# A change to a kernel

A Trainium2 kernel in Tile. Each change is traced through the code before it is run; then its result is given, and at the end why.

## The inputs

From the reference program:

~~~python
D_MODEL = 1024
BATCH = 1
SEQ = 2048
DEPTH = 1
GRID_W = 64
CTX_LEN = 256
N_MIXERS = 2
N_A_LAYERS = (DEPTH + N_MIXERS - 1) // N_MIXERS
N_B_LAYERS = DEPTH // N_MIXERS
EPS = 1e-6
HG_EXPAND = 128
HG_HEADS = D_MODEL // HG_EXPAND
HG_DK = HG_EXPAND
HG_DV = D_MODEL // HG_HEADS
HG_F = HG_HEADS * HG_DK
CHUNK = 64
D_RNN = D_MODEL
LRU_BLOCKS = 4
LRU_BW = D_RNN // LRU_BLOCKS
LRU_CONV_W = 4
LRU_C = 8.0
D_FF = 2816
FFN_CONV_W = 3
kernel_name = "hybrid_hgrn2_rglru_convffn_prefix_dit"
_drawn_inputs = setup_inputs
def setup_inputs(seed: int = 0) -> dict:
    key = jax.random.key(seed)
    ks = iter(jax.random.split(key, 32))
    nrm = lambda shape, s: jax.random.normal(next(ks), shape, jnp.float32) * s
    D = D_MODEL
    a0 = jax.random.uniform(next(ks), (N_B_LAYERS, 2, D_RNN), jnp.float32, 0.9, 0.999)
    sig = a0 ** (1.0 / LRU_C)
    lam = jnp.log(sig) - jnp.log1p(-sig)
    return {
        "x": nrm((BATCH, SEQ, D), 1.0),
        "c": nrm((BATCH, D), 1.0),
        "ctx": nrm((BATCH, CTX_LEN, D), 1.0),
        "c_ctx": nrm((D,), 1.0),
        "w_ada": nrm((DEPTH, D, 6 * D), D ** -0.5),
        "b_ada": nrm((DEPTH, 6 * D), 0.02),
        "norm_g": 1.0 + nrm((DEPTH, 2, D), 0.02),
        "hg_w_in": nrm((N_A_LAYERS, D, 5 * D), D ** -0.5),
        "hg_lb_logits": nrm((N_A_LAYERS + 1, 2, HG_F), 0.1),
        "hg_gnorm": 1.0 + nrm((N_A_LAYERS, HG_DV), 0.02),
        "hg_w_out": nrm((N_A_LAYERS, D, D), D ** -0.5),
        "lru_w_in": nrm((N_B_LAYERS, D, 2 * D_RNN), D ** -0.5),
        "lru_conv_w": nrm((N_B_LAYERS, LRU_CONV_W, D_RNN), LRU_CONV_W ** -0.5),
        "lru_conv_b": nrm((N_B_LAYERS, D_RNN), 0.02),
        "lru_wa": nrm((N_B_LAYERS, 2, LRU_BLOCKS, LRU_BW, LRU_BW), LRU_BW ** -0.5),
        "lru_ba": nrm((N_B_LAYERS, 2, D_RNN), 0.02),
        "lru_wx": nrm((N_B_LAYERS, 2, LRU_BLOCKS, LRU_BW, LRU_BW), LRU_BW ** -0.5),
        "lru_bx": nrm((N_B_LAYERS, 2, D_RNN), 0.02),
        "lru_lambda": lam,
        "lru_w_out": nrm((N_B_LAYERS, D_RNN, D), D_RNN ** -0.5),
        "ffn_w_up": nrm((DEPTH, D, 2 * D_FF), D ** -0.5),
        "ffn_conv_w": nrm((DEPTH, FFN_CONV_W, 2 * D_FF), FFN_CONV_W ** -0.5),
        "ffn_conv_b": nrm((DEPTH, 2 * D_FF), 0.02),
        "ffn_w_down": nrm((DEPTH, D_FF, D), D_FF ** -0.5),
        "final_g": 1.0 + nrm((D,), 0.02),
    }
def setup_inputs(seed=0):
    import zlib
    import numpy as np
    out = dict(_drawn_inputs(seed))
    spreads = {}
    factors = {'ctx': 8.0,
     'c_ctx': 6.804,
     'norm_g': 3.368,
     'hg_lb_logits': 8.0,
     'hg_gnorm': 4.748,
     'ffn_conv_b': 5.261,
     'final_g': 2.82}
    for name, (base, spread) in spreads.items():
        noise = np.random.default_rng([zlib.crc32(name.encode()), seed]).standard_normal(out[name].shape)
        drawn = base * np.exp(spread * noise) if base else spread * noise
        out[name] = __import__('jax').numpy.asarray(drawn.astype(out[name].dtype))
    for name, factor in factors.items():
        out[name] = (out[name] * factor).astype(out[name].dtype)
    return out
~~~

## The kernel

This version passes the check below. Parts that the changes do not touch are left out, as marked.

~~~python
import heapq
import numpy as np
from contextlib import ExitStack, contextmanager
import concourse.bass as bass
import concourse.tile as tile
import concourse.bacc as bacc
from concourse import mybir
from concourse.bass_utils import run_bass_kernel_spmd
F32 = mybir.dt.float32
F32R = mybir.dt.float32r
BF16 = mybir.dt.bfloat16
U32 = mybir.dt.uint32
AF = mybir.ActivationFunctionType
OP = mybir.AluOpType
AX = mybir.AxisListType
PSUM = bass.MemoryType.PSUM
DRAM = bass.MemoryType.DRAM
D = 1024
T = 2048
TC = 256
NH = 8
KT = 8
NT = T // 128
# ... lines 24 to 26 left out
HALF = T // 2
HT = NT // 2
HJ = HT // 2
# ... lines 30 to 32 left out
UT = 4
NS = 4 * UT
SEG = 33
def body(ctx, tc, a, out):
    nc = tc.nc
    pe, act, dve, pool, sp = nc.tensor, nc.scalar, nc.vector, nc.gpsimd, nc.sync
    cst = ctx.enter_context(tc.tile_pool(name="cst", bufs=1))
# ... lines 40 to 45 stand in the diff
    ident = cst.tile([128, 128], F32, name="ident")
    pool.memset(ident, 1.0)
    pool.affine_select(out=ident, in_=ident, pattern=[[-1, 128]], compare_op=OP.is_equal,
                       fill=0.0, base=0, channel_multiplier=1)
    def small(name, shape=(128, 8), dt=F32):
        return cst.tile(list(shape), dt, name=name)
    mhalf = small("mhalf")
    pool.memset(mhalf, -0.5)
    def rms_scale(dst, ss, n, width):
        dve.tensor_scalar(dst, ss, 1.0 / width, EPS, OP.mult, OP.add)
        pool.tensor_tensor(dst, dst, mhalf[:, 0:n], OP.pow)
    def split(h, l, src):
        i = act.activation(h, src, AF.Copy)
        j = dve.tensor_tensor(l, src, h.bitcast(F32), OP.subtract)
        return i.ins, j.ins
# ... lines 61 to 69 left out
    decb = small("decb", (128, NH, NT))
    def pool_(stack, name, bufs=1, **kw):
        return stack.enter_context(tc.tile_pool(name=name, bufs=bufs, reuse_waits="tile", **kw))
    def is_late(h, t):
        return h == NH - 1 and t == NT - 1
    def normalize(xt, junk, stp, on_act=False):
        ss = stp.tile([128, 1], F32, name="ss", tag="ss", bufs=2)
        rs = stp.tile([128, 1], F32, name="rs", tag="rs", bufs=2)
        act.activation(junk, xt, AF.Square, accum_out=ss)
        rms_scale(rs, ss, 1, D)
        if on_act:
            act.activation(xt, xt, AF.Copy, scale=rs)
        else:
            dve.tensor_scalar(xt, xt, rs, None, OP.mult)
    def transpose_mod(xt, hm, g, psp, A, B, tag, bufs, on_act):
        tp = psp.tile([128, 4, 128], F32, name="tp", tag=tag, bufs=bufs)
        for j in range(4):
            k = g * 4 + j
            pe.transpose(tp[:, j, :], xt[:, k * 128:(k + 1) * 128], ident)
        for j in range(4):
            k = g * 4 + j
            if on_act:
                act.activation(hm[:, k, :], tp[:, j, :], AF.Identity, bias=B[:, k:k + 1],
                               scale=A[:, k:k + 1])
            else:
                dve.tensor_scalar(hm[:, k, :], tp[:, j, :], A[:, k:k + 1], B[:, k:k + 1],
                                  OP.mult, OP.add)
    ch = ctx.enter_context(ExitStack())
    rawp = pool_(ch, "rawp", 2)
# ... lines 99 to 104 stand in the diff
    fix = pool_(c1, "fix")
    gp = pool_(c1, "gp", 2)
    xp = pool_(c1, "xp")
    def place(i, shape, dt, name):
        return hp.tile(shape, dt, name=name, tag=f"place{i}", bufs=1)
    TOK = [128, UT, 2, 4, 128]
    tok = {}
    tok_d = [[dr.tile(TOK, F32, name=f"tok{u}{kh}") for kh in range(2)] for u in range(2)]
    cxt = hq.tile([128, 2, 2, 2, 4, 128], F32R, name="cxt", tag="cxt", bufs=1)
    def block(u, kh):
        if (u, kh) not in tok:
# ... lines 116 to 122 stand in the diff
        src, r = (a["x"], t) if t >= 0 else (a["ctx"], t + 2)
        sp.dma_start(xt, src[r * 128:(r + 1) * 128])
    def load_w(h, ty):
        raw = rawp.tile([128, D], F32, name="raw", tag="raw")
        sp.dma_start(raw, a["w_in"][h, ty])
        w = wp.tile([128, 2, KT, 128], F32R, name="w", tag="w")
        split(w[:, 0], w[:, 1], raw.rearrange("p (k n) -> p k n", k=KT))
        return w
    def new_hm():
        return xp.tile([128, KT, 128], F32, name="hm", tag="hm", bufs=1)
    def load_x(xt, t, hm):
        x_tile(xt, t)
        normalize(xt, hm.rearrange("p k n -> p (k n)"), gp, on_act=True)
    HEAD0 = (2, 1, 3, 0)
# ... lines 137 to 144 stand in the diff
            for j, t in enumerate(ts):
                pe.transpose(tp[:, i, j], staged[t][:, k * 128:(k + 1) * 128], ident)
    def modulated(hm, tp, k, m, on_act):
        if on_act:
            return act.activation(hm, tp, AF.Identity, bias=B1[m][:, k:k + 1], scale=A1[m][:, k:k + 1])
        return dve.tensor_scalar(hm, tp, A1[m][:, k:k + 1], B1[m][:, k:k + 1], OP.mult, OP.add)
    with ExitStack() as c0:
        p0s = pool_(c0, "p0s", space=PSUM)
        silv = sil.rearrange("p (two k) -> p k two", two=2)
        silp = gp.tile([128, KT, 32], F32, name="silp", tag="kt", bufs=2)
        tps = [p0s.tile([128, 2, 2, 128], F32, name="tp", tag=f"tp{g}", bufs=1) for g in range(2)]
        mp = p0s.tile([128, 512], F32, name="mps")
# ... lines 157 to 163 stand in the diff
        def raw_w(ty):
            raw = rawp.tile([128, D], F32, name="raw", tag="raw")
            sp.dma_start(raw, a["w_in"][0, ty])
            return raw
        head0 = {}
        def split_head0(ty, raw):
            head0[ty] = w = wp.tile([128, 2, KT, 128], F32R, name="w", tag="w")
            return split(w[:, 0], w[:, 1], raw.rearrange("p (k n) -> p k n", k=KT))
# ... lines 172 to 176 left out
        dve.tensor_tensor(sil, sil, vec[:, V_C:V_C + 16], OP.mult)
        dve.tensor_copy(silp[:, :, 0:2], silv)
        for k in range(2, KT):
# ... lines 180 to 182 left out
            ada_load(act if k == KT - 1 else sp, k, 1)
# ... lines 184 to 186 left out
        for t in (-2, -1):
            normalize(staged[t], junk, gp)
        late_junk = place(2, [128, D], F32, "junk")
        for k in range(KT):
            for c in range(4):
                n = 2 * k + c // 2
                pe.matmul(mp[32 * c:32 * c + 32], silp[:, k],
                          ada[n // 4][:, n % 4, c % 2 * 512:(c % 2 + 1) * 512],
                          start=k == 0, stop=k == KT - 1, skip_group_check=True)
        m2 = gp.tile([128, 512], F32, name="m2", tag="q", bufs=2)
        act.activation(m2, mp, AF.Copy)
        for j in range(4):
            pe.transpose(mt[:, j], m2[:, j * 128:(j + 1) * 128], ident)
# ... lines 200 to 209 left out
        hmc = [gp.tile([128, 2, 2, 128], F32, name="hm", tag="gv"[g % 2], bufs=2) for g in range(4)]
# ... lines 211 to 227 left out
        with behind_of(made):
            for t in (0, 1):
                normalize(staged[t], late_junk, gp)
            split_head0(3, head_raw[3])
            for t in (2, 3):
                normalize(staged[t], late_junk, gp)
        l0, l1 = vec[:, V_LB:V_LB + 16], vec[:, V_LB + 16:V_LB + 32]
        lbw = gp.tile([128, 2, 128], F32, name="lbw", tag="so", bufs=2)
# ... lines 236 to 243 left out
        dve.tensor_tensor(mx, e2[:, 0], e2[:, 1], OP.add)
        dve.reciprocal(mx, mx)
        dve.tensor_tensor(lb, e2[:, 0], mx, OP.mult)
        dve.tensor_tensor(oml, e2[:, 1], mx, OP.mult)
    def gate_row(g, i, bias_col, p=rawp):
        sp.dma_start(g, m_rows[i].to_broadcast([128, D]))
        b = p.tile([128, D], F32, name="raw", tag="raw")
        sp.dma_start(b, a["b_ada"][:, bias_col:bias_col + D].to_broadcast([128, D]))
        dve.tensor_tensor(g, g, b, OP.add)
    wos = {}
    def w_out_part(v, k):
        i = 2 * (k // 4) + (v == "l")
        if i not in wos:
# ... lines 257 to 263 stand in the diff
        for hs in q4s:
            oi = oi_tile()
            for j in range(4):
                h = hs.start + j
                pe.matmul(oi[:, j], kq[:, 1, h], Sb[:, h], start=True, stop=True)
            ois.append(oi)
        for hs, oi in zip(q4s, ois):
            o = o_[:, hs]
            dve.tensor_tensor(o, o, oi, OP.add)
# ... lines 273 to 286 stand in the diff
            act.activation(o_[:, h], o_[:, h], AF.Copy, scale=rs[:, h:h + 1])
    def heads_turn(o_, g_, gh, gl, tp_tile):
        for hs in q4s:
            tp = tp_tile()
            for j in range(4):
                pe.transpose(tp[:, j], o_[:, hs.start + j], ident)
            dve.tensor_tensor(tp, tp, g_[:, hs], OP.mult)
            split(gh[:, hs], gl[:, hs], tp)
    first_out = []
    def mixer_scan():
        ps = pool_(c1, "ps", space=PSUM)
# ... lines 298 to 312 left out
        masks = [m.bitcast(U32).to_broadcast([128, UT, 128]) for m in (mb, mf)]
        scs = [ps.tile([128, UT, 128], F32, name=f"sc{d}", tag=f"sc{d}", bufs=1)
# ... lines 315 to 329 left out
        clock = [0]
        agenda = []
        def at(when, f):
            heapq.heappush(agenda, (when, len(asked), f))
            asked.append(when)
# ... lines 335 to 355 left out
        def make_tok(t):
            got = []
            def load():
                got.append(xp.tile([128, D], F32, name="xt", tag="xt", bufs=1))
# ... lines 360 to 366 left out
        def unit_tok(u, k):
            tp = ps.tile([128, 1, UT, 128], F32, name="tp", tag=places[k % 3], bufs=1)
            turn_tok(tp, range(UT * u, UT * u + UT), (k,))
            hm = gp.tile([128, UT, 128], F32, name="hm", tag="g", bufs=2)
# ... lines 371 to 385 left out
        def factors(h, u, t0, q):
# ... lines 387 to 394 left out
            def mid(name, shape=(2, NS, 32), bufs=2):
                return gp.tile([128, *shape], F32, name=name, tag=name, bufs=bufs)
# ... lines 397 to 435 left out
            qi = mid("qi")
# ... lines 437 to 448 left out
            dve.tensor_tensor(halves(qp, 1), halves(qp, 1), halves(rt, 1), OP.mult)
            kd = mid("kd", bufs=1)
            scaled(kd, ke, TBf[:, 0:4:3])
            dve.tensor_tensor(halves(ke, 0), halves(ke, 0), halves(rt, 0), OP.mult)
            return kd, sd, ke, qp, qi, qm, km
        def turned(kd, s0, n):
            tr = ps.tile([128, n, 2, 128], F32, name="tr", tag="tr")
            for i in range(n):
                for d in range(2):
                    pe.transpose(tr[:, i, d], kd[:, d, 4 * (s0 + i):4 * (s0 + i) + 4], ident)
            kt = gp.tile([128, 2, 2, 128], F32, name="kt", tag="kt", bufs=2)
            act.activation(kt[:, 0:n], tr, AF.Copy)
            return kt
        def values(z, n):
            vt = gp.tile([128, UT, 128], F32, name="vt", tag="vt", bufs=1)
            act.activation(vt[:, 0:n], z, AF.Copy)
            v = gp.tile([128, UT, 128], F32, name="v", tag="v", bufs=2)
            def turn():
                tr = ps.tile([128, n, 128], F32, name="tr", tag="tr")
                for i in range(n):
                    pe.transpose(tr[:, i], vt[:, i], ident)
                act.activation(v[:, 0:n], tr, AF.Copy)
            return v, turn
        def context_state(h, kd, sd, v):
            kt = turned(kd, 0, 2)
            kv = ps.tile([128, 2, 2, 128], F32, name="kv", tag="kv")
            for s in range(2):
                for d in range(2):
                    pe.matmul(kv[:, d, s], kt[:, s, d], v[:, s], start=True, stop=True)
            kb = gp.tile([128, 2, 128], F32, name="kb", tag="sk", bufs=2)
            act.activation(kb, kv[:, 0], AF.Copy)
            dve.tensor_copy(Sf[:, h], kv[:, 1, 0])
            dve.scalar_tensor_tensor(Sf[:, h], Sf[:, h], sd[:, 1, 1:2], kv[:, 1, 1],
# ... lines 482 to 487 stand in the diff
            at_ = gp.tile([128, UT, 128], F32, name="at", tag="at", bufs=2)
            q_ = act if h == NH - 1 and t0 == NT - UT else sp
            def scores():
                def score(d, s, k, kc, q, qc):
                    pe.matmul(scs[d][32 * kc:32 * kc + 32, s, 32 * qc.start:32 * qc.stop], k, q,
                              start=True, stop=True, skip_group_check=True)
                kts.append(turned(kd, 0, 2))
                for s in range(UT):
                    for j in range(4):
                        qc = slice(2 - j // 2 * 2, 4 - j // 2 * 2)
                        score(0, s, km[:, s, j], j, qm[:, s, qc], qc)
                    for d in range(2):
                        for j in range(4):
                            qc = slice(j // 2 * 2, j // 2 * 2 + 2) if j % 2 == 1 - d \
                                else slice(j, j + 1)
                            score(d, s, ke[:, d, 4 * s + j], j,
                                  qp[:, d, 4 * s + qc.start:4 * s + qc.stop], qc)
                kts.append(turned(kd, 2, 2))
                for d in range(2):
                    dve.copy_predicated(ABs[d], masks[d], scs[d])
                dve.tensor_tensor(at_, *ABs, OP.add)
            def stepped(p):
                if p == 0:
# ... lines 511 to 551 stand in the diff
            def second():
                outputs(0)
                stepped(1)
            return scores, (vs.append, lambda: stepped(0), second, lambda: outputs(1))
# ... lines 556 to 562 stand in the diff
        spare = []
        def spare_raw():
            if not spare:
                spare.extend([hq.tile([128, 4, D], F32, name="spare", tag="cxt", bufs=1), 0])
            spare[1] += 1
            return spare[0][:, (spare[1] - 1) % 4]
        ones = small("ones", (128, 1))
        pool.memset(ones, 1.0)
        def ada_rest():
            for i in range(4):
                acc_ = xp.tile([128, D], F32, name="acc", tag="xt", bufs=1)
                c = (2 + i) * D
                for k in range(KT):
                    raw = spare_raw()
                    sp.dma_start(raw, a["w_ada"][k * 128:(k + 1) * 128, c:c + D])
                    if k == 0:
                        dve.tensor_scalar(acc_, raw, sil[:, k:k + 1], None, OP.mult)
                    else:
                        dve.scalar_tensor_tensor(acc_, raw, sil[:, k:k + 1], acc_, OP.mult, OP.add)
                    if k < KT - 1:
                        yield
                row = spare_raw()[0:1]
                for n in range(2):
                    z = ps.tile([1, 512], F32, name="z", tag="pj", bufs=3)
                    pe.matmul(z, ones, acc_[:, n * 512:(n + 1) * 512], start=True, stop=True)
                    act.activation(row[:, n * 512:(n + 1) * 512], z, AF.Copy)
                sp.dma_start(m_rows[i], row)
# ... lines 590 to 625 stand in the diff
            def weight(ty):
                if ty not in w:
                    w[ty] = load_w(h, ty)
                return w[ty]
            t0 = [HT * g, HT * g + UT]
            first = g == h == 0
            made, vs, qs = {}, {}, {}
            if g == 0:
                for d in range(2):
                    gates(d, h, None, project(weight(2 - d), None))
                ckd, csd = factors(h, None, None, None)
                if first:
                    made_tok = []
                    for k in range(3):
                        at(clock[0] + 2 * k, lambda k=k: made_tok.append(unit_tok(0, k)))
                cv, turn = values(project(weight(3), None), 2)
                at(clock[0] + 2, turn)
                at(clock[0] + 6, lambda: context_state(h, ckd, csd, cv))
            def gate(u):
                for d in range(2):
                    gates(d, h, u, project(weight(2 - d), u))
            def query(u, after):
                q = swish(project(weight(0), u), "q")
                scores, made[u] = unit_steps(h, t0[u], factors(h, u, t0[u], q))
                at(clock[0] + after, scores)
            def value(u, after):
                v, turn = values(project(weight(3), u), UT)
                made[u][0](v)
                at(clock[0] + 2, turn)
                if after:
                    finish(u, after)
            def finish(u, after):
                for f, dt in zip(made[u][1:], after):
                    at(clock[0] + dt, f)
            def out_gate(u):
                keep_gate(h, t0[u], swish(project(weight(4), u), "g"))
            if first:
                zs = [ps.tile([128, UT, 128], F32, name="z", tag="pj", bufs=3) for _ in range(2)]
                def more(t):
                    with behind_of(made_tok[-1]):
                        normalize(staged[t], late_junk, gp)
                for i in range(UT):
                    at(clock[0] + 1 + 2 * i, lambda i=i: more(UT + i))
                for k in range(KT):
                    at(clock[0] + 10 + 2 * k, lambda k=k: unit_tok(1, k))
                for k in range(KT):
                    for d, z in enumerate(zs):
                        step(z, weight(2 - d), block(0, k // 4), k)
                    if k + 3 < KT:
                        made_tok.append(unit_tok(0, k + 3))
                    if k == 3:
                        split_head0(0, head_raw[0])
                for d, z in enumerate(zs):
# ... lines 679 to 685 left out
                out_gate(0)
                out_gate(1)
                return
            gate(0)
            query(0, 16)
# ... lines 691 to 704 stand in the diff
            out_gate(1)
        for g in range(2):
            for h in range(NH):
                if g == 0 and 2 <= h < 6:
                    for n in range(2):
                        for i, f in enumerate(make_tok(HT + 2 * (h - 2) + n)):
                            at(clock[0] + 8 + 44 * n + 8 * i, f)
                if g == 1 and h == 0:
                    for u in range(2):
# ... lines 714 to 730 stand in the diff
    sh2, sc2 = small("sh2"), small("sc2")
    def mrow_T(i):
        return m_rows[i].rearrange("o (k p) -> p (o k)", p=128)
    sp.dma_start(sh2, mrow_T(1))
    sp.dma_start(sc2, mrow_T(2))
    dve.tensor_tensor(B2, sh2, vec[:, V_BA + 24:V_BA + 32], OP.add)
    dve.tensor_tensor(A2, sc2, vec[:, V_BA + 32:V_BA + 40], OP.add)
    dve.scalar_tensor_tensor(A2, A2, 1.0, vec[:, V_NG + 8:V_NG + 16], OP.add, OP.mult)
# ... lines 739 to 742 left out
    rhs_d = [{n: dr.tile(RH, F32, name=f"rhs{h}{n}") for n in RIGHT} for h in range(2)]
    NC = NFF // 2
    m_d = [[dr.tile([128, NC, HT, 128], F32, name=f"m{i}{k}") for k in range(2)] for i in range(2)]
    t_d = [[dr.tile([128, 512], F32, name=f"t{i}{c}") for c in range(NC)] for i in range(2)]
    h2s = ctx.enter_context(ExitStack())
    h2p = pool_(h2s, "h2p", side="right")
# ... lines 749 to 761 left out
    def split_w(p, src, tag, bufs):
        w = p.tile([128, 2, 4, 128], F32R, name="w", tag=tag, bufs=bufs)
        split(w[:, 0], w[:, 1], src)
# ... lines 765 to 770 left out
    kqs2 = qp.tile([128, 2, 2, NH, 128], F32, name="kq", tag="kq", bufs=1)
# ... lines 772 to 790 left out
    class Pair:
# ... lines 792 to 801 left out
        def sums_in_place(self):
# ... lines 803 to 805 left out
            act.activation(v["A11"], v["S1"], AF.Copy)
            self.src = {"S3": v["A21"], "S4": v["A12"], "S1": v["A11"], "A22": v["A22"]}
        def split(self, n, w=None):
            if n in self.w:
                return
            if n == "S3" and n not in self.src:
                s3 = self.src["A21"]
                pool.tensor_tensor(s3, self.src["A11"], s3, OP.subtract)
                self.src[n] = s3
            if n == "S4" and n not in self.src:
                s2 = self.src["S2"]
                pool.tensor_tensor(s2, self.src["A12"], s2, OP.subtract)
                self.src[n] = s2
            if w is None:
                w = wp.tile([128, 2, 4, 128], F32R, name="w", tag="w", bufs=RING)
            split(w[:, 0], w[:, 1], self.src[n])
            self.w[n] = w
    begun, behind = [], []
    first = [Pair(1, q) for q in range(2)]
    def mixer_out(c3):
        wn = pool_(c3, "wn", 2)
        wk = pool_(c3, "wk", 2)
        ps = pool_(c3, "ps2", 2, space=PSUM)
        def load_stash(i, n, t):
            v = kqs2[:, t % 2] if i == 0 else ogs2[:, i - 2:i - 2 + n, t % 2]
            sp.dma_start(v, stash[t][:, i:i + n])
        def outs(t):
            return ogs2[:, 0, t % 2]
        def gates(t):
            return ogs2[:, 1, t % 2]
        def heads(t, between=()):
            if t:
# ... lines 838 to 844 stand in the diff
                       lambda: ps.tile([128, 4, 128], F32, name="tp", tag="tr", bufs=4))
            return gh, gl
        def residual(n, lat, gh, gl, between={}):
            cs = slice(n * 512, (n + 1) * 512)
            y = ps.tile([128, 512], F32, name="y", tag="y")
            for k in range(KT):
                pe.matmul(y, gh[:, k], w_out_part("h", k)[:, cs], start=k == 0, stop=False)
                pe.matmul(y, gh[:, k], w_out_part("l", k)[:, cs], start=False, stop=False)
                pe.matmul(y, gl[:, k], w_out_part("h", k)[:, cs], start=False, stop=k == KT - 1)
                if k in between:
                    between[k]()
            dve.tensor_tensor(lat[:, cs], lat[:, cs], y, OP.add)
        def norm_steps(lat, xn):
            ss = wn.tile([128, 1], F32, name="ss", tag="ss")
            rs = wn.tile([128, 1], F32, name="rs", tag="rs")
            act.activation(xn, lat, AF.Square, accum_out=ss)
            return (lambda: rms_scale(rs, ss, 1, D),
                    lambda: None,
                    lambda: dve.tensor_scalar(xn, lat, rs, None, OP.mult))
        odd, last_put = [], []
        def put(n, t, src):
            half, j = t // HT, t % HT // 2
            if half == 1 and n in EARLY:
                split(rhs[n][:, j, 0], rhs[n][:, j, 1], src)
                return
            if t:
                w = split_w(rawp, src, "raw", 2)
                (sp if t > 1 else act).dma_start(rhs_d[half][n][:, j], w.bitcast(F32))
                return
            w = last_put.pop(0)
            split(w[:, 0], w[:, 1], src)
            act.dma_start(rhs_d[half][n][:, j], w.bitcast(F32))
        def norm2(t, xn, on_act=True):
            hm = wn.tile([128, KT, 128], F32, name="hm", tag="hm", bufs=3)
            for g in range(2):
# ... lines 880 to 886 stand in the diff
                odd.append(hm)
                return
            hm1 = odd.pop()
            a1, b1 = hm1[:, 0:4], hm1[:, 4:8]
            dve.tensor_tensor(a1, a1, a, OP.subtract)
            dve.tensor_tensor(b1, b1, a1, OP.subtract)
            put("B11", t, a)
            put("B21", t, b)
            put("T1", t, a1)
            put("T2", t, b1)
# ... lines 897 to 903 stand in the diff
        def load_lat(t):
            lat = wn.tile([128, D], F32, name="lat", tag="lat")
            sp.dma_start(lat, a["x"][t * 128:(t + 1) * 128])
            return lat
        def turn():
            gs.append(heads_T(t - 1))
            if t > 1:
                load_stash(3, 1, t - 2)
            if t > 2:
                load_stash(2, 1, t - 3)
        next_lat = load_lat(NT - 1)
        for t in range(NT - 1, -1, -1):
            lat = next_lat
            steps = ()
            if prev is not None:
                xn = wn.tile([128, D], F32, name="xn", tag="xn", bufs=1)
                steps = norm_steps(prev, xn)
            if 1 < t < NT - 1:
                heads(t - 2, steps)
            else:
                for f in steps:
                    f()
            if t:
# ... lines 927 to 936 stand in the diff
                    p.load()
            if t == 0:
                for q, p in enumerate(first):
                    p.split("A11", hp.tile([128, 2, 4, 128], F32R, name="w", tag=("Sf", "Sb")[q],
                                           bufs=1))
                norm2(1, xn)
# ... lines 943 to 948 stand in the diff
            if prev is not None and t:
                norm2(t + 1, xn)
            sp.dma_start(lat_d[t], lat)
            prev = lat
        xn = wn.tile([128, D], F32, name="xn", tag="xn", bufs=1)
# ... lines 954 to 957 left out
        last_put.extend([pl[1][:, i] for i in (2, 3)] + [pl[2][:, i] for i in range(3)])
        for q, p in enumerate(first):
            p.split("A12", pl[0][:, q])
        for q, p in enumerate(first):
            p.sums(dve, *[pl[1][:, q, i].bitcast(F32) for i in range(2)])
        for q, p in enumerate(first):
            p.split("S2", pl[0][:, 2 + q])
        al = []
        for q, p in enumerate(first):
            z = ps.tile([128, HJ, 128], F32, name="z", tag="y")
            acc_mm(z, p.w.pop("A11"), rhs["B11"], True)
            u2 = h2p.tile([128, HJ, 128], F32, name="u2", tag="u2", bufs=2)
            act.activation(u2, z, AF.Copy)
            al.append((z, u2))
        for q, p in enumerate(first):
            z, u2 = al[q]
            acc_mm(z, p.w.pop("A12"), rhs["B21"], False)
            ug = u_tile(h2p, "g")
            act.activation(cols(ug, 0), z, AF.Copy)
            begun.append((u2, ug))
            if q == 0:
                behind.append(tc.cur_priority)
                norm2(0, xn)
        for q, p in enumerate(first):
            u2, _ = begun[q]
            z = ps.tile([128, HJ, 128], F32, name="z", tag="oi")
# ... lines 984 to 989 left out
    wp = pool_(ctx, "wp")
    fa, fr, fp = [ctx.enter_context(ExitStack()) for _ in range(3)]
    rp = pool_(fr, "rp", side="right")
    wk = pool_(fa, "wka", 2)
    ps = pool_(fp, "psa", 2, space=PSUM)
# ... lines 995 to 1162 left out
    ps = pool_(fb, "psb", 8, space=PSUM)
# ... lines 1164 to 1174 left out
    st = {}
    def left_raw():
        return wk.tile([128, HALF], F32, name="lr", tag="lr", bufs=4)
# ... lines 1178 to 1214 left out
        raw = []
# ... lines 1216 to 1242 left out
    def residual2(t, dh, v):
        cs = slice(dh * 512, (dh + 1) * 512)
        lat = wk.tile([128, 512], F32, name="latd", tag="latd", bufs=3)
# ... lines 1246 to 1250 left out
        act.activation(sq, v, AF.Square, accum_out=sums[:, dh, t:t + 1])
    def finish(t, vs):
        ss = wk.tile([128, 1], F32, name="ssf", tag="ssf", bufs=2)
        rs = wk.tile([128, 1], F32, name="rsf", tag="rsf", bufs=2)
# ... lines 1255 to 1308 left out
    for s in range(N):
        ph, c = divmod(s, NC)
        if s == 4:
# ... lines 1312 to 1314 left out
            wk = pool_(fb, "wkb")
# ... lines 1316 to 1385 left out
~~~

## The check

Each version is built for the chip and then run in the instruction-level simulator with its race detector on. The run must end, and the outputs must be finite and agree with the reference within bounds. A version can fail by a data race, a semaphore race, a deadlock, NaN or inf, wrong values, a read of memory that it has not written, or a refusal by the build. The simulator fills memory that was never written with NaN and refuses most reads of bytes that still belong to an earlier tile. Tile gives a tile its slot at its first write; tiles of one tag take their slots in the order in which the code first writes them, while other ready work may be reordered; a deadlock over slots is found when the kernel is built.

## Change 1, to the kernel above

~~~diff
--- before.py
+++ after.py
@@ -40,6 +40,7 @@
     dr = ctx.enter_context(tc.tile_pool(name="dr", bufs=1, space=DRAM))
     m_rows = [dr.tile([1, D], F32, name=f"m_row{i}") for i in range(4)]
     stash = [dr.tile([128, 4, NH, 128], F32, name=f"stash{i}") for i in range(NT)]
+    wsc_d = [dr.tile([128, D], F32, name=f"wsc{k}") for k in range(KT)]
     lat_d = [dr.tile([128, D], F32, name=f"lat{i}") for i in range(NT)]
     vec = cst.tile([128, V_N], F32, name="vec")
     sp.dma_start(vec, a["vecs"])
@@ -99,6 +100,7 @@
     hp = pool_(ch, "hp")
     Sf = hp.tile([128, NH, 128], F32, name="Sf", tag="Sf", bufs=1)
     Sb = hp.tile([128, NH, 128], F32, name="Sb", tag="Sb", bufs=1)
+    lp = pool_(ch, "lp")
     c1 = ctx.enter_context(ExitStack())
     wp = pool_(c1, "wp", 4)
     hq = pool_(c1, "hq")
@@ -116,7 +118,7 @@
             tok[u, kh] = place(2 * u + kh, TOK, F32R, "tok")
         return tok[u, kh]
     def put_tok(hm, t, kh):
-        b = xp.tile([128, 2, 4, 128], F32R, name="stg", tag="stg", bufs=1)
+        b = lp.tile([128, 2, 4, 128], F32R, name="stg", tag="stg", bufs=1)
         split(b[:, 0], b[:, 1], hm[:, 4 * kh:4 * kh + 4])
         sp.dma_start(tok_d[t // UT - 2][kh][:, t % UT], b.bitcast(F32))
     def x_tile(xt, t):
@@ -137,8 +139,8 @@
     staged = {}
     def stage(t):
         tag = ("ke", "ke", "qp", "qp", "qi", "qi", "xt", "hm", "stg", "raw")[t + 2]
-        p = {"xt": xp, "hm": xp, "stg": xp, "raw": rawp}.get(tag, gp)
-        staged[t] = p.tile([128, D], F32, name="x0", tag=tag, bufs=1 if p is xp else 2)
+        p = {"xt": xp, "hm": xp, "stg": lp, "raw": rawp}.get(tag, gp)
+        staged[t] = p.tile([128, D], F32, name="x0", tag=tag, bufs=1 if p in (xp, lp) else 2)
         x_tile(staged[t], t)
     def turn_tok(tp, ts, ks):
         for i, k in enumerate(ks):
@@ -157,7 +159,7 @@
         mt = p0s.tile([128, 4, 128], F32, name="mt")
         tps += [p0s.tile([128, 2, 2, 128], F32, name="tp", tag=f"tp{g}", bufs=1) for g in (2, 3)]
         ada = [place(i, [128, 4, D], F32, "wada") for i in range(4)]
-        junk = xp.tile([128, D], F32, name="junk", tag="stg", bufs=1)
+        junk = lp.tile([128, D], F32, name="junk", tag="stg", bufs=1)
         def ada_load(q, k, i):
             n = 2 * k + i
             q.dma_start(ada[n // 4][:, n % 4], a["w_ada"][k * 128:(k + 1) * 128, i * D:(i + 1) * D])
@@ -257,7 +259,7 @@
             wos[i] = place(i, [128, 4, D], F32R, "wo")
         return wos[i][:, k % 4]
     q4s = [slice(q4 * 4, (q4 + 1) * 4) for q4 in range(2)]
-    def heads_core(kq, o_, t, oi_tile, small_tile, between=()):
+    def heads_core(kq, o_, t, oi_tile, small_tile, between=(), urgent=False):
         between = list(between)
         ss, rs = small_tile("ss8"), small_tile("rs8")
         ois = []
@@ -273,14 +275,18 @@
             if between:
                 between.pop(0)()
             act.activation(oi, o, AF.Square)
-        for h in range(NH):
-            dve.scalar_tensor_tensor(Sb[:, h], Sb[:, h], decb[:, h, t:t + 1],
-                                     kq[:, 0, h], OP.mult, OP.add)
+        def forward(hs):
+            for h in hs:
+                dve.scalar_tensor_tensor(Sb[:, h], Sb[:, h], decb[:, h, t:t + 1],
+                                         kq[:, 0, h], OP.mult, OP.add)
+        forward(range(0, 4) if urgent else range(NH))
         for hs, oi in zip(q4s, ois):
             dve.tensor_reduce(ss[:, hs], oi, AX.X, OP.add)
         if between:
             between.pop(0)()
         rms_scale(rs, ss, NH, 128)
+        if urgent:
+            forward(range(4, NH))
         o = o_[:, 0:4]
         dve.tensor_tensor(o, o, rs[:, 0:4, None].to_broadcast([128, 4, 128]), OP.mult)
         for h in range(4, NH):
@@ -482,6 +488,10 @@
                                      OP.mult, OP.add)
             dve.scalar_tensor_tensor(Sb[:, h], kb[:, 1], sd[:, 0, 0:1], kb[:, 0],
                                      OP.mult, OP.add)
+        def f_state(h, t0):
+            if t0 >= HT and h >= NH - 2:
+                return tops[0][:, 4 * (NH - 1) + h - NH + 2]
+            return Sf[:, h]
         def unit_steps(h, t0, made):
             kd, sd, ke, qp, qi, qm, km = made
             kts, states, vs = [], [], []
@@ -511,41 +521,40 @@
                     states.append(gp.tile([128, UT - 1, 128], F32, name="states", tag="states",
                                           bufs=1))
                 kt, v = kts[p], vs[0]
-                st = [Sf[:, h]] + [states[0][:, i] for i in range(UT - 1)] + [Sf[:, h]]
+                late = is_late(h, t0 + 2 * p + 1)
+                st = [f_state(h, t0)] + [states[0][:, i] for i in range(UT - 1)] + [f_state(h, t0)]
                 kv = ps.tile([128, 2, 2, 128], F32, name="kv", tag="kv")
                 for d in (1, 0):
                     for i in range(2):
                         pe.matmul(kv[:, d, i], kt[:, i, d], v[:, 2 * p + i], start=True, stop=True)
-                for i in range(2):
+                for i in range(1 if late else 2):
                     s = 2 * p + i
                     dve.scalar_tensor_tensor(st[s + 1], st[s], sd[:, 1, s:s + 1], kv[:, 1, i],
                                              OP.mult, OP.add)
                 sk = gp.tile([128, 2, 128], F32, name="sk", tag="sk", bufs=2)
-                n = 2
-                if is_late(h, t0 + 2 * p + 1):
-                    n = 1
-                    act.activation(tops[0][:, 0, h], kv[:, 0, 1], AF.Copy)
-                    pool.tensor_copy(tops[0][:, 1, h],
-                                     qi[:, 0, 4 * UT - 4:].rearrange("p g t -> p (g t)"))
-                act.activation(sk[:, 0:n], kv[:, 0, 0:n], AF.Copy)
-                for i in range(n):
+                act.activation(sk, kv[:, 0], AF.Copy)
+                if late:
+                    last_kv.append(sk)
+                for i in range(1 if late else 2):
                     s, t = 2 * p + i, t0 + 2 * p + i
                     q_.dma_start(stash[t][:, 0, h], sk[:, i])
                     sp.dma_start(stash[t][:, 1, h],
                                  qi[:, 0, 4 * s:4 * s + 4].rearrange("p g t -> p (g t)"))
             def outputs(p):
                 v = vs[0]
-                st = [Sf[:, h]] + [states[0][:, i] for i in range(UT - 1)]
+                st = [f_state(h, t0)] + [states[0][:, i] for i in range(UT - 1)]
                 o = ps.tile([128, 2, 128], F32, name="o", tag="o")
                 for i in range(2):
                     s = 2 * p + i
+                    late = is_late(h, t0 + s)
                     pe.matmul(o[:, i], qi[:, 1, 4 * s:4 * s + 4], st[s], start=True, stop=False)
+                    if late:
+                        pe.matmul(o[:, i], qi[:, 0, 4 * s:4 * s + 4], Sb[:, h], start=False, stop=False)
                     pe.matmul(o[:, i], at_[:, s], v[:, s], start=False, stop=True)
+                n = 1 if late else 2
+                if late:
+                    last_out(o[:, 1])
                 so = gp.tile([128, 2, 128], F32, name="so", tag="so", bufs=2)
-                n = 2
-                if is_late(h, t0 + 2 * p + 1):
-                    n = 1
-                    act.activation(tops[0][:, 2, h], o[:, 1], AF.Copy)
                 act.activation(so[:, 0:n], o[:, 0:n], AF.Copy)
                 for i in range(n):
                     q_.dma_start(stash[t0 + 2 * p + i][:, 2, h], so[:, i])
@@ -556,7 +565,7 @@
         def keep_gate(h, t0, g):
             for i in range(UT):
                 if is_late(h, t0 + i):
-                    pool.tensor_copy(tops[0][:, 3, h], g[:, i])
+                    last_turn(g[:, i])
                 else:
                     (act if h == NH - 1 and t0 >= HT else sp).dma_start(
                         stash[t0 + i][:, 3, h], g[:, i])
@@ -590,36 +599,79 @@
                 yield
         g1s = []
         def gate1():
-            g1 = xp.tile([128, D], F32, name="g1", tag="xt", bufs=1)
+            g1 = xp.tile([128, D], F32, name="g1", tag="hm", bufs=1)
             gate_row(g1, 0, 2 * D)
             g1s.append(g1)
-        wraw, tops = {}, []
-        def out_weight(k):
-            if k < 4:
-                raw = rawp.tile([128, D], F32, name="raw", tag="raw")
-            else:
-                if k % 2 == 0:
-                    wraw[k, k + 1] = wp.tile([128, 2, D], F32, name="wraw", tag="w")
-                raw = wraw[k // 2 * 2, k // 2 * 2 + 1][:, k % 2]
+        def out_scaled(k, then):
+            raw = spare_raw()
             sp.dma_start(raw, a["w_out"][k * 128:(k + 1) * 128, :])
             dve.scalar_tensor_tensor(raw, raw, vec[:, V_GN:V_GN + 1], g1s[0], OP.mult, OP.mult)
+            at(then, lambda: sp.dma_start(wsc_d[k], raw))
+        wraw, tops, last_kv, last_o, gls = {}, [], [], [], []
+        def load_out_weight(k):
             if k < 4:
-                split(w_out_part("h", k), w_out_part("l", k), raw)
-        def load_top():
-            tops.append(hq.tile([128, 4, NH, 128], F32, name="top", tag="cxt", bufs=1))
-            sp.dma_start(tops[0][:, :, 0:NH - 1], stash[NT - 1][:, :, 0:NH - 1])
-        banks = ["sc0", "sc1"]
-        def last_heads():
-            heads_core(tops[0], tops[0][:, 2], NT - 1,
-                       lambda: ps.tile([128, 4, 128], F32, name="oi", tag=banks.pop(0), bufs=1),
-                       lambda n: gp.tile([128, NH], F32, name=n, tag=n, bufs=1))
-        def last_turn():
-            gh = hp.tile([128, KT, 128], F32R, name="gh", tag="Sf", bufs=1)
-            gl = rawp.tile([128, KT, 128], F32R, name="gl", tag="raw")
-            first_out.append((gh, gl))
-            banks.extend(["kv", "tr"])
-            heads_turn(tops[0][:, 2], tops[0][:, 3], gh, gl,
-                       lambda: ps.tile([128, 4, 128], F32, name="tp", tag=banks.pop(0), bufs=1))
+                p, tag = ((xp, "hm"), (xp, "xt"), (rawp, "raw"), (rawp, "raw"))[k]
+                wraw[k] = p.tile([128, D], F32, name="wraw", tag=tag, bufs=1 if p is xp else 2)
+            elif k % 2 == 0:
+                w = wp.tile([128, 2, D], F32, name="wraw", tag="w")
+                wraw[k], wraw[k + 1] = w[:, 0], w[:, 1]
+            sp.dma_start(wraw[k], wsc_d[k])
+        def split_out_weight(k):
+            split(w_out_part("h", k), w_out_part("l", k), wraw[k])
+        def load_top(hs):
+            if not tops:
+                tops.append(hq.tile([128, 4 * NH, 128], F32, name="top", tag="cxt", bufs=1))
+                pool.tensor_copy(tops[0][:, 4 * (NH - 1):4 * (NH - 1) + 2], Sf[:, NH - 2:NH])
+                gls.extend(p.tile([128, KT, 128], F32R, name="gh", tag=m, bufs=1)
+                           for p, m in ((hp, "Sf"), (lp, "stg")))
+            hs = slice(hs[0], hs[-1] + 1)
+            for i in range(4):
+                sp.dma_start(top_part(i)[:, hs], stash[NT - 1][:, i, hs])
+        def top_part(i):
+            return tops[0][:, (NH - 1) * i:(NH - 1) * (i + 1)]
+        def top_outputs(hs):
+            n, t = len(hs), NT - 1
+            kv, qb, o, g = [top_part(i) for i in range(4)]
+            ss, rs = [gp.tile([128, NH], F32, name=m, tag=m, bufs=2) for m in ("ss8", "rs8")]
+            oi = ps.tile([128, n, 128], F32, name="oi", tag="o")
+            for j, h in enumerate(hs):
+                pe.matmul(oi[:, j], qb[:, h], Sb[:, h], start=True, stop=True)
+            r = slice(hs[0], hs[-1] + 1)
+            dve.tensor_tensor(o[:, r], o[:, r], oi, OP.add)
+            for j, h in enumerate(hs):
+                act.activation(oi[:, j], o[:, h], AF.Square, accum_out=ss[:, j:j + 1])
+            for h in hs:
+                dve.scalar_tensor_tensor(Sb[:, h], Sb[:, h], decb[:, h, t:t + 1], kv[:, h],
+                                         OP.mult, OP.add)
+            rms_scale(rs[:, 0:n], ss[:, 0:n], n, 128)
+            for j, h in enumerate(hs):
+                act.activation(o[:, h], o[:, h], AF.Copy, scale=rs[:, j:j + 1])
+        def top_turned(hs):
+            r = slice(hs[0], hs[-1] + 1)
+            tp = ps.tile([128, len(hs), 128], F32, name="tp", tag="tr")
+            for j, h in enumerate(hs):
+                pe.transpose(tp[:, j], top_part(2)[:, h], ident)
+            dve.tensor_tensor(tp, tp, top_part(3)[:, r], OP.mult)
+            split(gls[0][:, r], gls[1][:, r], tp)
+        def last_out(o):
+            h, t = NH - 1, NT - 1
+            ss, rs = [gp.tile([128, NH], F32, name=m, tag=m, bufs=2) for m in ("ss8", "rs8")]
+            y = gp.tile([128, 2, 128], F32, name="y15", tag="so", bufs=2)
+            act.activation(y[:, 0], o, AF.Square, accum_out=ss[:, 0:1])
+            rms_scale(rs[:, 0:1], ss[:, 0:1], 1, 128)
+            act.activation(y[:, 1], o, AF.Copy, scale=rs[:, 0:1])
+            dve.scalar_tensor_tensor(Sb[:, h], Sb[:, h], decb[:, h, t:t + 1], last_kv[0][:, 1],
+                                     OP.mult, OP.add)
+            def turn():
+                tp = ps.tile([128, 128], F32, name="tp", tag="tr")
+                pe.transpose(tp, y[:, 1], ident)
+                last_o.append(tp)
+            at(clock[0] + 5, turn)
+        def last_turn(g):
+            h, tp = NH - 1, last_o[0]
+            dve.tensor_tensor(tp, tp, g, OP.mult)
+            split(gls[0][:, h], gls[1][:, h], tp)
+            first_out.append(tuple(gls))
         rest = ada_rest()
         def head(g, h):
             w = head0 if g == h == 0 else {}
@@ -691,14 +743,18 @@
             gate(1)
             last = g == 1 and h == NH - 1
             query(1, 13 if last else 14)
+            if last:
+                weight(4)
+                for k in range(4):
+                    at(clock[0] + 2 + k, lambda k=k: load_out_weight(k))
             value(0, (4, 7, 10) if last else (5, 9, 13))
             if last:
+                for n, k in enumerate((4, 5, 6, 7)):
+                    at(clock[0] + n, lambda k=k: load_out_weight(k))
                 value(1, (3, 5, 7))
-                at(clock[0] + 9, last_heads)
                 out_gate(0)
-                weight(4)
-                for n, k in enumerate((4, 5, 6, 7, 0, 1, 2, 3)):
-                    at(clock[0] + n, lambda k=k: out_weight(k))
+                for k in range(4):
+                    at(clock[0] + 1 + 2 * k, lambda k=k: split_out_weight(k))
             else:
                 out_gate(0)
                 value(1, (5, 9, 13))
@@ -714,17 +770,25 @@
                         for kh in range(2):
                             del tok[u, kh]
                             sp.dma_start(block(u, kh).bitcast(F32), tok_d[u][kh])
-                if g == 1 and h < NH - 1:
-                    for i in range(5):
-                        at(clock[0] + 4 + 16 * i, lambda: next(rest, None))
-                if g == 1 and h == NH - 1:
-                    at(clock[0] + 12, load_top)
-                    at(clock[0] + 4, gate1)
+                if g == 1 and h < NH - 2:
+                    for i in range(6):
+                        at(clock[0] + 4 + 13 * i, lambda: next(rest, None))
+                if g == 1 and h == 2:
+                    at(clock[0] + 2, gate1)
+                if g == 1 and 2 <= h < 6:
+                    for i in range(2):
+                        at(clock[0] + 24 + 40 * i,
+                           lambda k=2 * (h - 2) + i, t=clock[0] + 30 + 40 * i: out_scaled(k, t))
+                if g == 1 and h >= NH - 2:
+                    c, hss = clock[0], ((0, 1, 2, 3), (4, 5)) if h < NH - 1 else ((NH - 2,),)
+                    at(c + 8 if h < NH - 1 else c + 14, lambda hss=hss: load_top(sum(hss, ())))
+                    for i, hs in enumerate(hss):
+                        at(c + 34 + 12 * i, lambda hs=hs: top_outputs(hs))
+                        at(c + 42 + 12 * i, lambda hs=hs: top_turned(hs))
                 head(g, h)
         run(1 << 30)
-        last_turn()
         for k in range(4, KT):
-            split(w_out_part("h", k), w_out_part("l", k), wraw[k // 2 * 2, k // 2 * 2 + 1][:, k % 2])
+            split_out_weight(k)
     mixer_scan()
     c1.close()
     A2, B2 = small("A2"), small("B2")
@@ -838,7 +902,7 @@
                 load_stash(0, 2, t - 1)
             kq, o_ = kqs2[:, t % 2], outs(t)
             heads_core(kq, o_, t, lambda: ps.tile([128, 4, 128], F32, name="oi", tag="oi"),
-                       lambda n: wk.tile([128, NH], F32, name=n, tag=n), between)
+                       lambda n: wk.tile([128, NH], F32, name=n, tag=n), between, t == NT - 2)
         def heads_T(t):
             gh, gl = [ghl2[:, t % 2, i] for i in range(2)]
             heads_turn(outs(t), gates(t), gh, gl,
@@ -880,7 +944,7 @@
                 transpose_mod(xn, hm, g, ps, A2, B2, "tr", 4, on_act)
             a, b = hm[:, 0:4], hm[:, 4:8]
             if t % 2:
-                t3 = wn.tile([128, 4, 128], F32, name="t3", tag="t3")
+                t3 = wn.tile([128, 4, 128], F32, name="t3", tag="t3", bufs=1)
                 dve.tensor_tensor(t3, b, a, OP.subtract)
                 put("B22", t, b)
                 put("T3", t, t3)
@@ -897,7 +961,8 @@
             dve.tensor_tensor(b, b, b1, OP.subtract)
             put("T4", t, b)
         load_stash(0, 2, NT - 2)
-        load_stash(2, 2, NT - 2)
+        load_stash(2, 1, NT - 2)
+        load_stash(3, 1, NT - 2)
         load_stash(2, 1, NT - 3)
         gs = [first_out[0]]
         prev = None
@@ -927,10 +992,9 @@
                 next_lat = load_lat(t - 1)
             g = gs.pop(0)
             if t == NT - 1:
-                residual(0, lat, *g, between={3: lambda: heads(t - 1)})
-                heads(t - 2)
+                residual(0, lat, *g, between={KT - 1: lambda: heads(t - 1)})
             else:
-                residual(0, lat, *g, between={1: turn} if t else {})
+                residual(0, lat, *g, between={KT - 1 if t == NT - 2 else 1: turn} if t else {})
             if t == 1:
                 load_rhs(1, "T2")
                 for p in first:
@@ -943,6 +1007,7 @@
             residual(1, lat, *g)
             if t == NT - 1:
                 turn()
+                heads(t - 2)
                 sp.dma_start(conv[:, 0:V_CN], a["conv"])
             if t == 0:
                 load_rhs(1, "T1")
~~~

### Trace

1. The hunks, in order.
   - `wsc_d`: eight DRAM tiles, [128, D].
   - `lp`: new pool in `ch`. Tag "stg" (4 KiB) moves there from `xp`, in `put_tok`, `stage` and `junk`.
   - `heads_core`: `urgent` splits the Sb update into heads 0–3 and 4–7.
   - `f_state`: for t0 >= HT and h = 6, 7 the forward state sits in `tops[0]` columns 28, 29.
   - `stepped`/`outputs`/`keep_gate`: the last head's token tile 15 is finished on chip (`last_kv`, `last_out`, `last_turn`).
   - `gate1` moves to tag "hm". `out_scaled`, `load_out_weight`, `split_out_weight`, `load_top`, `top_outputs` and `top_turned` are new or rewritten.
   - `head` and the g/h loop: new agenda times.
   - Mixer: `heads` passes `urgent`, `t3` goes to bufs=1, a stash load is split, and `heads(t - 2)` and `turn` move.

2. Clock scale. A projection has KT = 8 k steps. Taking one clock per step (`run` and `step` are left out), a non-first head has ten projections, 80 clocks: gate(0) 16, query(0) 24, gate(1) 40, query(1) 48, value(0) 56, then out_gate(0) 64, value(1) 72, out_gate(1) 80. For the last head, value(1) ends at 64 and the two out gates follow.

3. `ada_rest`: does every `next` still occur, and in time for `gate1`? There are 8 yields per i over 4 i, so 32 yields and a 33rd call that ends it. Six calls in each of heads 0–5 make 36. Row 0 is written by call 8, in head 1; `gate1` runs at head 2, clock 2. Row 3 comes in head 5. Counts suffice.

4. `gate1` on "hm" (bufs=1): the earlier holders are the staged tile of t = 5 and the `new_hm` tiles of g = 0. Accumulators keep "xt" until head 5. The next "hm" is `load_out_weight(0)` in head 7, while the last reader of g1 is k = 7, head 5, clock 64. No overlap.

5. `spare_raw` is a ring of four inside one tile. `out_scaled` at 24 stores at 30, and at 64 stores at 70. Between them a `rest` call at 30 or 69 takes at most two pieces (k = 7, `row`). The fourth take would be needed to hit the same piece. k runs 0..7 as 2*(h-2)+i for h = 2..5, and the default arguments bind k and t. Each `wsc_d[k]` is written by head 5 and read in head 7.

6. `tops` replaces `spare` on "cxt": 32*128*4 = 16 KiB, equal to 2*2*2*4*128*4. Spare's last use is head 5 at 70; `load_top` is at head 6 clock 8. Is `stash[15]` complete for heads 0–5 then? Head 5's `value(1, (5, 9, 13))` registers at 72, so `outputs(1)` is at 85, that is head 6 clock 5, before 8. `keep_gate` is at 80. Head 7 loads head 6 at 14, also after 5. Parts 0..3 match the stash order kv, q, o, g. Column 7 of tile 15 is never stored and never loaded (`hs` stops at 6).

7. Forward state: `pool.tensor_copy` copies Sf[:, 6:8] to columns 28:30; `top_part` covers 0..27, so nothing overlaps. GPSIMD touches SBUF only, legal. The first `f_state(6, ..)` use is near 61, after 8. Could Sf still be used when `gh` takes its tag? Its first write is `top_turned` at 42; heads 0–5 finished by 5, and heads 6 and 7 use `tops`. `gl` on "stg" follows `put_tok`, which belongs to g = 0. Both are 4 KiB. That closes the Sf question.

8. Last unit, p = 1, s = 3, t = 15. `stepped(1)` writes states[2] for s = 2 and skips s = 3, whose result nothing needs. `sk` is copied whole and appended; no later "sk" tile exists. In `outputs(1)`, o[:, 1] gets three matmuls, start on the first and stop on the third. By the Trainium skill's page on PSUM, the first clears the has_written bits of the bank, and o[:, 0] is already complete, so its data stay. lhsT qi[:, 0] with Sb equals the old kq[:, 1] with Sb. `n` uses the value of `late` from i = 1, so only o[:, 0] goes to the stash.

9. `last_out`: Square into y[:, 0] with the sum in ss[:, 0:1], a power, then the scaled copy to y[:, 1]; width 128 as before. Sb[:, 7] is updated with decb and last_kv[:, 1] after the matmul read it. y and `so` are two tiles of tag "so" with two slots. The transpose runs five clocks later.

10. Does `last_o[0]` exist when `last_turn` reads it? V = 64: outputs at V+7, turn at V+12, out_gate(1) ends V+16 and `keep_gate` follows its projection. Does another "tr" tile get in between? `values` turn is at V+2, scores at 61, `top_turned` at 42. None after 76, so the single slot holds no cycle. The one PSUM operand of the product is tp; g is in SBUF.

11. `top_outputs`: groups (0–3), (4, 5), (6), plus 7 in `last_out`, so each Sb head is updated once. Tag "o" now also holds an oi of up to 2 KiB, one bank still. `top_turned` follows eight clocks later and writes every column; 7 comes from `last_turn`, completing gh and gl before `first_out`.

12. Output weights: w tiles of head 7 are loaded in order 2, 1, 0, 4, 3. With four slots, 3 takes 2's, wraw 4–5 takes 1's, wraw 6–7 takes 0's. Gates and queries are finished by 48. Raw: 4, 3, then wraw 2 and 3; nothing needs "raw" before they are split. "place" 0 and 1 hold unit 0's tokens, last read in out_gate(0), and splits of k < 4 register after it. k >= 4 waits for `run(1 << 30)`.

13. Mixer. heads(14) now runs after k = 7, then residual(1), turn (heads_T(14), gates 13 to slot 1, outs 12 to slot 0), then heads(13), which reads slot 1. outs slot 0 was read by heads_T(14) first. At t = 14, heads(12) precedes turn, and turn needs heads(13), done. `urgent` only reorders DVE work; all eight heads update. `t3` single: its readers are the splits in `put` of the same call, so no cycle.

14. Space: during the token scan "stg" only changes pool; ss8 and rs8 add bytes in tens. During the mixer `lp` adds 4096 bytes and `t3` returns 4*128*4 = 2048, net +2048. The total cannot be formed, since many pools are left out; this remains open.

15. Forecast: the riskiest access is gh in Sf's slot during head 6, closed by `f_state` moving heads 6 and 7 into `tops`. The next is `last_o`, closed by V+12 against V+16. Residual doubt lies in 2 KiB of space and the left-out `run`. A pass is forecast.

Verdict before the run: it passes the check (chance of passing: 77 in 100).

### Result

The version passed the check. It also gave the right result on a Trainium2 chip.

## Why change 1 passed

A near version produced NaN or inf:

~~~text
NonfiniteError: stash15_79 has 16384 nan elements, 16.666666666666664%
~~~

From that version to this one:

~~~diff
--- before.py
+++ after.py
@@ -782,5 +782,5 @@
                 if g == 1 and h >= NH - 2:
                     c, hss = clock[0], ((0, 1, 2, 3), (4, 5)) if h < NH - 1 else ((NH - 2,),)
-                    at(c + 2 if h < NH - 1 else c + 14, lambda hss=hss: load_top(sum(hss, ())))
+                    at(c + 8 if h < NH - 1 else c + 14, lambda hss=hss: load_top(sum(hss, ())))
                     for i, hs in enumerate(hss):
                         at(c + 34 + 12 * i, lambda hs=hs: top_outputs(hs))
~~~

The easiest break is `load_top` in head 6, which copies `stash[NT - 1]` for heads 0–5 back on chip. Head 5's last output store, `q_.dma_start(stash[t0 + 2 * p + i][:, 2, h], so[:, i])`, sits on the agenda through `value(1, (5, 9, 13))`. At one clock per step (the scheduler lines are left out), value(1) ends at 72. `stepped(1)` then runs at 81 and `outputs(1)` at 85; an 80-clock head makes these clocks 1 and 5 of head 6. The line `at(c + 8 if h < NH - 1 else c + 14, ...)` puts the load after both.

The near version's `c + 2` falls between them. Parts 0 and 1 of head 5 are stored, and its gate too, but part 2 is not. The load is then written before the store, so no dependency makes it wait, and it reads DRAM never written. The message fits: one six-head part is 128*6*128 = 98304 elements, and one head is 16384, the reported sixth. That the missing part is `o` of head 5 is likely; the message names only `stash15`.

The deciding rule comes from the code and the check: agenda order fixes program order, and unwritten memory holds NaN.

The trace in hindsight. The forecast was right. Step 6 decided it: "`outputs(1)` is at 85, that is head 6 clock 5, before 8". The near version's failure at 2 and this version's pass at 8 agree with that 5.

One statement is too wide: step 2 gives ten projections to every non-first head, but under `if g == 0:` a head also projects the context three times, so the count of ten and the 80 clocks hold only for the heads of g = 1. Every clock that the trace uses lies in g = 1, so no conclusion changes. Recounted: 32 yields and a 33rd call, 16 KiB for `tops`, V+12 against V+16, net +2048 bytes.

Step 2 rested on left-out lines for one clock per step; the two runs bracket its consequence but do not prove every clock. Step 14 left the space total open; the pass settles it. Step 15 named the reuse of Sf's slot as riskiest, while the near run shows the smaller margin lay in step 6, three clocks.

To carry over. When a kernel's agenda moves a DRAM read-back near a delayed store, compute the clocks of both across the head boundary, for every part loaded. A load placed in program order before its store gets no dependency to make it wait.
